# A change to a kernel

A Trainium2 kernel in raw Bass. Each change is traced through the code before it is run; then its result is given, and at the end why.

## The inputs

From the reference program:

~~~python
D_MODEL = 1024
BATCH = 1
SEQ = 256
DEPTH = 2
D_FF = 2816
DN_HEADS = 4
DN_HEAD_DIM = 128
DN_KEY_DIM = DN_HEADS * DN_HEAD_DIM
DN_VAL_DIM = DN_HEADS * DN_HEAD_DIM
DN_CONV = 4
DN_CHUNK = 64
CV_CHANNELS = 512
CV_KERNEL = 31
MLA_HEADS = 4
MLA_Q_LORA = 384
MLA_KV_LORA = 256
MLA_NOPE = 128
MLA_ROPE = 64
MLA_V = 128
ATTN_BLOCK = 128
ROPE_THETA = 10000.0
N_BRANCHES = 3
DEEPNORM_ALPHA = (2 * DEPTH) ** 0.25
DEEPNORM_BETA = (8 * DEPTH) ** -0.25
NORM_EPS = 1e-5
IN_SIZES = (DN_KEY_DIM, DN_KEY_DIM, DN_VAL_DIM, DN_VAL_DIM, DN_HEADS, DN_HEADS,
            2 * CV_CHANNELS, MLA_Q_LORA, MLA_KV_LORA, MLA_ROPE, N_BRANCHES * D_MODEL)
D_IN = sum(IN_SIZES)
N_MIXERS = 2
CONV_WIDTH = 3
ATTN_GROUPS = ((128, 1), (512, 4), (2048, 16))
N_GROUPS = len(ATTN_GROUPS)
HEADS_PER_GROUP = 5
HEAD_DIM = 64
ATTN_WIDTH = N_GROUPS * HEADS_PER_GROUP * HEAD_DIM
N_EXPERTS = 8
TOP_K = 2
D_FF_EXPERT = 2816
RMS_EPS = 1e-6
N_EVEN = (DEPTH + 1) // 2
N_ODD = DEPTH // 2
def setup_inputs(seed=0):
    out = dict(first_inputs(seed))
    for name, value in second_inputs(seed + 1).items():
        if name != "x":
            out[name + "_2"] = value
    return out
def setup_inputs(seed=0):
    import zlib
    import numpy as np
    out = dict(_drawn_inputs(seed))
    spreads = {}
    factors = {'b_gate': 8.0,
     'dn_a_log': 2.888,
     'dn_norm_w': 18.223,
     'cv_glu_b': 7.794,
     'cv_dw_b': 6.033,
     'cv_ln_g': 8.0,
     'cv_ln_b': 8.0,
     'cv_b_pw2': 4.579,
     'mla_q_norm_w': 8.0,
     'mla_kv_norm_w': 8.0}
    for name, (base, spread) in spreads.items():
        noise = np.random.default_rng([zlib.crc32(name.encode()), seed]).standard_normal(out[name].shape)
        drawn = base * np.exp(spread * noise) if base else spread * noise
        out[name] = jnp.asarray(drawn.astype(out[name].dtype))
    for name, factor in factors.items():
        out[name] = (out[name] * factor).astype(out[name].dtype)
    return out
~~~

## The kernel

This version passes the check below. Parts that the changes do not touch are left out, as marked.

~~~python
from contextlib import ExitStack
import numpy as np
import concourse.bass as bass
from concourse import mybir
F32 = mybir.dt.float32
I32 = mybir.dt.int32
ALU = mybir.AluOpType
ACT = mybir.ActivationFunctionType
AX = mybir.AxisListType
P = 128
SEQ, D, DEPTH = 256, 1024, 2
TT = SEQ // P
KD = D // P
FF, FSTEP = 2816, 256
NS = FF // FSTEP
FB = FSTEP // P
HEADS, HD, CHUNK = 4, 128, 64
CV, TAPS = 512, 31
CB = CV // P
QL, KVL, NOPE, ROPE, VD = 384, 256, 128, 64, 128
HALF = ROPE // 2
QB, KVB = QL // P, KVL // P
ALPHA = (2 * DEPTH) ** 0.25
LN_EPS, RMS_EPS, L2_EPS = 1e-5, 1e-6, 1e-6
MLA_SCALE = (NOPE + ROPE) ** -0.5
DN_SCALE = HD ** -0.5
MASKED = -1e30
C_Z, C_GLU, C_CQ, C_KR, C_GATE = 1536, 2056, 3080, 3720, 3784
PANEL = 512
GATE_PANELS = 3 * D // PANEL
AH, AD, AG, AJ = 15, 64, 3, 5
AW = AH * AD
A_SCALE = AD ** -0.5
DILATIONS = (1, 4, 16)
NE = 8
MOD_UNITS = 12
MOD_COLS = 3 * D // MOD_UNITS
FFN_LAYER = 2 * NS
MIX_USES = 20
LN_LAYER = 3
ROW_GATE, ROW_CONV, ROW_GLU, ROW_DWB, ROW_LNG, ROW_LNB, ROW_PW, ROW_QN, ROW_KVN, ROWS = (
    0, 24, 72, 80, 84, 88, 92, 100, 103, 105)
TWO_PI = 2 * np.pi
ROUND = 1.5 * 2.0 ** 23
PI_A = 6.28125
PI_B = float((np.array(TWO_PI - PI_A, np.float32).view(np.int32) & np.int32(-4096)).view(np.float32))
PI_C = float(np.float32(TWO_PI - PI_A - PI_B))
PI_SAFE = 3.1415925
MIXER_PANELS = (
# ... lines 50 to 61 left out
SECOND_PANELS = (
# ... lines 63 to 69 left out
PANEL_WORDS = max(sum(-(-rows // P) * cols for _, rows, cols in [(m, r, c) for m, _, r, _, c in pieces])
                  for _, pieces in MIXER_PANELS + SECOND_PANELS)
def landed(use):
    return 16 * sum(len(MIXER_PANELS[u][1]) for u in range(use % 2, use + 1, 2))
LANDED_LAYER = [landed(MIX_USES - 2), landed(MIX_USES - 1)]
def landed_second(use):
    return DEPTH * LANDED_LAYER[use % 2] + 16 * sum(len(SECOND_PANELS[u][1]) for u in range(use % 2, use + 1, 2))
def build(nc, a, out):
    with ExitStack() as ctx:
        def sb(name, shape, dt=F32):
            return ctx.enter_context(nc.sbuf_tensor(name, shape, dt))
        def sem(name):
            return ctx.enter_context(nc.semaphore(name))
        def v3(tile, at, *dims):
            n = int(np.prod(dims))
            piece = tile[:, at:at + n]
            if len(dims) == 1:
                return piece
            names = "abcd"[:len(dims)]
            return piece.rearrange(f"p ({' '.join(names)}) -> p {' '.join(names)}", **dict(zip(names, dims)))
        gate_w = sb("gate_w", [P, KD, FSTEP])
        up_w = sb("up_w", [P, KD, FSTEP])
# ... lines 92 to 94 left out
        mod_sum = sb("mod_sum", [P, 3 * D])
        H = sb("H", [P, TT, D])
        HT = sb("HT", [P, KD, SEQ])
        ffn_tmp = sb("ffn_tmp", [P, 2 * FB * SEQ])
# ... lines 99 to 104 left out
        ones = sb("ones", [P, P])
        causal = sb("causal", [P, P])
        prefix = sb("prefix", [P, P])
# ... lines 108 to 114 left out
        mod_col = sb("mod_col", [P, 2 * DEPTH * 24])
# ... lines 116 to 123 left out
        small = sb("small", [P, 328])
        arena = sb("arena", [P, 21552])
        banks = ctx.enter_context(nc.psum_tensor("banks", [P, 8, 512], F32))
        acc = banks[:, 0:4, :].rearrange("p (t n) c -> p t (n c)", t=TT)
        sig = v3(ffn_tmp, 0, FB, SEQ)
        act_t = v3(ffn_tmp, FB * SEQ, FB, SEQ)
# ... lines 130 to 180 left out
        x_norm = v3(arena, 0, TT, D)
# ... lines 182 to 192 left out
        a_o = v3(arena, 19584, TT, AW)
        a_oT = v3(arena, 9728, KD, SEQ)
        a_t = v3(mod_sum, 0, 2, AW)
        a_t2 = v3(mod_unit, 0, 2, AW)
        diag = v3(mod_unit, 0, KD, P)
        experts_sum = v3(arena, 2048, TT, D)
        gate_row = row_g
        log_g, beta = small[:, 0:8], small[:, 8:16]
        cum, total, chunk_total = small[:, 16:24], small[:, 24:32], small[:, 32:48]
        logits = v3(small, 48, TT, 8)
        soft_x, soft_n = small[:, 64:72], small[:, 72:80]
        tok_sum, tok_scale = small[:, 80:96], small[:, 96:112]
        k_scale, dec_scale, chunk_e = small[:, 112:120], small[:, 120:128], small[:, 128:144]
# ... lines 206 to 212 left out
        mod_scale = small[:, 300:308]
        a_neg, a_sum, a_up, a_coef, a_low = small[:, 0:30], small[:, 32:62], small[:, 64:94], small[:, 96:126], small[:, 126:136]
        r_log, r_first, r_eq, r_second = v3(small, 136, TT, NE), small[:, 152:154], v3(small, 156, TT, NE), small[:, 172:174]
        r_top, r_hot1, r_hot2 = small[:, 174:176], v3(small, 176, TT, NE), v3(small, 192, TT, NE)
        r_exp, r_w1, r_rest, r_rank = small[:, 208:210], small[:, 210:212], v3(small, 212, TT, NE), small[:, 232:240]
        route = small[:, 256:272]
        setup_in, setup_row = sem("setup_in"), sem("setup_row")
        const_ready, setup_done, setup_turned = sem("const_ready"), sem("setup_done"), sem("setup_turned")
        pos_ready, col_ready, angle_ready, rope_ready = sem("pos_ready"), sem("col_ready"), sem("angle_ready"), sem("rope_ready")
        gate_in, up_in, down_in, mod_in = sem("gate_in"), sem("up_in"), sem("down_in"), sem("mod_in")
        gate_done, up_done, down_done = sem("gate_done"), sem("up_done"), sem("down_done")
        silu_done, act_ready, mod_used = sem("silu_done"), sem("act_ready"), sem("mod_used")
        mod_summed, mod_col_done = sem("mod_summed"), sem("mod_col_done")
# ... lines 226 to 258 left out
        diag_ready, grow_done, grow_ready, conv_ready = sem("diag_ready"), sem("grow_done"), sem("grow_ready"), sem("conv_ready")
        a_rotated, a_turned, a_qk_ready = sem("a_rotated"), sem("a_turned"), sem("a_qk_ready")
        a_scored, a_masked, a_max, a_exp = sem("a_scored"), sem("a_masked"), sem("a_max"), sem("a_exp")
        a_pT_done, a_pT_ready, a_o_done, a_o_ready = sem("a_pT_done"), sem("a_pT_ready"), sem("a_o_done"), sem("a_o_ready")
        a_oT_done, a_oT_ready = sem("a_oT_done"), sem("a_oT_ready")
        route_done, route_exp, route_ready = sem("route_done"), sem("route_exp"), sem("route_ready")
        acc_free, out_ready, stored = sem("acc_free"), sem("out_ready"), sem("stored")
        block = ctx.enter_context(nc.Block())
        @block.sync
        def _(sp):
            def row(ap):
                return ap.to_broadcast([P, ap.shape[-1]])
            def ffn_loads(gate, up, down, n, mod=None, extra=None):
                def loads(s, c, j):
                    sp.wait_ge(gate_done, n + s + 1)
                    sp.dma_start(gate_w[:], gate[:, :, c]).then_inc(gate_in, 16)
                    sp.wait_ge(up_done, n + s + 1)
                    sp.dma_start(up_w[:], up[:, :, c]).then_inc(up_in, 16)
                    if mod is not None:
                        mod_load(s, c)
                    sp.wait_ge(down_done, n + s + 1)
                    sp.dma_start(down_w[:], down[:, j, :]).then_inc(down_in, 16)
                def mod_load(s, c):
                    source, m = mod
                    sp.wait_ge(mod_used, m * MOD_UNITS + s + 1)
                    sp.dma_start(mod_w, source[:, :, c]).then_inc(mod_in, 16)
                for s in (0, 1):
                    loads(s, slice(s * FSTEP, (s + 1) * FSTEP), slice(s * FB, (s + 1) * FB))
                if extra is not None:
                    extra()
                with sp.Fori(2, NS) as s:
                    loads(s, bass.ds(s * FSTEP, FSTEP), bass.ds(s * FB, FB))
                if mod is not None:
                    mod_load(NS, slice(NS * MOD_COLS, 3 * D))
            def by_k(ap):
                return ap.rearrange("(k p) n -> p k n", p=P)
            def of_layer(name, l):
                w = a[name][bass.ds(l, 1)]
                return w.rearrange("o (k p) n -> p (o k) n", p=P)
            def panel_load(pieces, use, parity, l=None):
                sp.wait_ge(panel_used, use + 1)
                at = 0
                for name, r0, nr, c0, cols in pieces:
                    k = -(-nr // P)
                    src = a[name][bass.ds(l, 1), r0:r0 + nr, c0:c0 + cols] if l is not None else a[name][0:1, r0:r0 + nr, c0:c0 + cols]
                    if nr % P:
                        dst = panel[parity][0:nr, at:at + cols]
                        src = src.rearrange("o p n -> p (o n)")
                    else:
                        dst = v3(panel[parity], at, k, cols)
                        src = src.rearrange("o (k p) n -> p (o k) n", p=P)
                    sp.dma_start(dst, src).then_inc(panel_in[parity], 16)
                    at += k * cols
            def norm_loads(which, l):
                sp.dma_start(row_g[:], row(a[which + "_g"][bass.ds(l, 1), :])).then_inc(norm_in, 16)
                sp.dma_start(row_b[:], row(a[which + "_b"][bass.ds(l, 1), :])).then_inc(norm_in, 16)
            def param_loads(l):
                def to(at, n, name, pat, **kw):
                    sp.dma_start(rows[at:at + n, 0, :], a[name][bass.ds(l, 1)].rearrange(pat, **kw)).then_inc(param_in, 16)
# ... lines 318 to 326 left out
                sp.dma_start(rows[0:TAPS * CB, 1, :],
                             a["cv_dw_w"][bass.ds(l, 1)].rearrange("o j (b p) -> (o j b) p", p=P)).then_inc(param_in, 16)
                sp.dma_start(norm_row[:], row(a["dn_norm_w"][bass.ds(l, 1), :])).then_inc(param_in, 16)
                sp.dma_start(head_rows[:, 0:HEADS], row(a["dn_a_log"][bass.ds(l, 1), :])).then_inc(param_in, 16)
                sp.dma_start(head_rows[:, HEADS:], row(a["dn_dt_bias"][bass.ds(l, 1), :])).then_inc(param_in, 16)
            sp.dma_start(H[:], a["x"][0].rearrange("(t p) d -> p t d", p=P)).then_inc(setup_in, 16)
            sp.dma_start(rows[0:96, 0, :], a["mod_b_2"].rearrange("i j (b p) -> (i j b) p", p=P)).then_inc(setup_row, 16)
# ... lines 334 to 343 left out
                def first_extra():
                    param_loads(l)
                    norm_loads("ln1", l)
# ... lines 347 to 352 left out
                ffn_loads(of_layer("ffn2_w_gate", l), of_layer("ffn2_w_up", l), of_layer("ffn2_w_down", l), n + NS,
                          (mod[:, 1].rearrange("o (k p) n -> p (o k) n", p=P), l * 2 + 1), lambda: norm_loads("ln3", l))
            for use, (name, pieces) in enumerate(SECOND_PANELS):
                panel_load(pieces, DEPTH * MIX_USES + use, use % 2)
                if name == "conv_out" and use == 7:
                    ffn_loads(by_k(a["ffn_w_gate_2"][0]), by_k(a["ffn_w_up_2"][0]), by_k(a["ffn_w_down_2"][0]), DEPTH * FFN_LAYER)
            with sp.Fori(0, NE) as e:
                expert = [a[name][0, bass.ds(e, 1)].rearrange("o (k p) n -> p (o k) n", p=P)
                          for name in ("moe_w_gate_2", "moe_w_up_2", "moe_w_down_2")]
                ffn_loads(*expert, DEPTH * FFN_LAYER + NS + e * NS)
            sp.wait_ge(norm_done, DEPTH * LN_LAYER * TT)
            sp.dma_start(row_b[:], row(a["final_g_2"].rearrange("(o d) -> o d", o=1))).then_inc(norm_in, 16)
            for t in range(TT):
                sp.wait_ge(out_ready, t + 1)
                sp.dma_start(out[0, t * P:(t + 1) * P, :], H[:, t, :]).then_inc(stored, 16)
            sp.wait_ge(stored, 16 * TT)
        @block.gpsimd
        def _(pool):
            def keep(tile, op, pattern, base, step, fill):
                pool.drain()
                nc.gpsimd.affine_select(out=tile, in_=tile, pattern=pattern, compare_op=op, fill=fill, base=base,
                                        channel_multiplier=step)
            for tile, value in ((ident, 0.0), (ones, 1.0), (causal, 0.0), (prefix, 1.0), (strict, 1.0), (same, 1.0),
                                (in_chunk, 0.0), (level, 1.0)):
                nc.gpsimd.memset(tile[:], value)
            nc.gpsimd.memset(glu_pad[:, :, 0:32], 0.0)
            for j in range(HALF):
                nc.gpsimd.memset(small[:, 160 + j:161 + j], float(np.float32(10000.0) ** np.float32(-j / HALF)))
            keep(ident[:], ALU.not_equal, [[-1, P]], 0, 1, 1.0)
            keep(causal[:], ALU.is_ge, [[-1, P]], 0, 1, MASKED)
            keep(prefix[:], ALU.is_ge, [[1, P]], 0, -1, 0.0)
            keep(strict[:], ALU.is_ge, [[-1, P]], -1, 1, 0.0)
            for i in range(6):
                b = 1 << i
                m = P // (2 * b)
                tile = level[:, i, :].rearrange("p (m s r) -> p m s r", s=2, r=b)
                keep(tile, ALU.is_ge, [[-2 * b, m], [0, 2], [0, b]], -b, 1, 0.0)
                keep(tile, ALU.is_ge, [[2 * b, m], [0, 2], [0, b]], 2 * b - 1, -1, 0.0)
            pool.drain()
            nc.gpsimd.memset(prefix[0:CHUNK, CHUNK:], 0.0)
            pool.drain()
            nc.gpsimd.memset(strict[CHUNK:, 0:CHUNK], 0.0)
            pool.drain()
            nc.gpsimd.memset(same[0:CHUNK, CHUNK:], 0.0)
            pool.drain()
            nc.gpsimd.memset(same[CHUNK:, 0:CHUNK], 0.0)
            for half in range(2):
                pool.drain()
                nc.gpsimd.memset(in_chunk[half * CHUNK:(half + 1) * CHUNK, half, :], 1.0)
            pool.drain()
            for i in range(6):
                b = 1 << i
                nc.gpsimd.memset(level[:, i, :].rearrange("p (m s r) -> p m s r", s=2, r=b)[:, :, 1, :], 0.0)
            pool.drain().then_inc(const_ready, 1)
            pool.wait_ge(angle_ready, 1)
            nc.gpsimd.memset(band[:, 0, :, :], 0.0)
            keep(band[:, 0, 1, :], ALU.is_ge, [[1, P]], 0, -1, MASKED)
            for g in range(AG):
                for i in (0, 2):
                    keep(band[:, g, i, :], ALU.is_ge, [[-1, P]], 0, 1, MASKED)
            pool.drain().then_inc(setup_done, 1)
            with pool.Fori(0, DEPTH) as l:
                pool.wait_ge(z_taken, l + 1)
                z = z_tok.rearrange("p t (h v) -> p (t h) v", h=HEADS)
                nc.gpsimd.tensor_tensor(z, z, norm_row[:].rearrange("p (o v) -> p o v", o=1).to_broadcast([P, TT * HEADS, HD]),
                                        ALU.mult).then_inc(z_scaled, 1)
                pool.wait_ge(lower_ready, l + 1)
                for i in range(1, 6):
                    if i > 1:
                        pool.wait_ge(turn_done, l * 10 + 2 * (i - 1))
                    nc.gpsimd.tensor_tensor(part.rearrange("p t h c -> p (t h) c"), lower.rearrange("p t h c -> p (t h) c"),
                                            level[:, i:i + 1, :].to_broadcast([P, TT * HEADS, P]), ALU.mult).then_inc(part_ready, 1)
        mm = nc.tensor.matmul
        def turn(out, tile):
            k = tile.shape[0]
            return nc.tensor.transpose(out, tile, ident[0:k, 0:k])
        def ffn_gate(pe, n, s):
            pe.wait_ge(gate_in, (n + s) * 16 + 16)
            pe.wait_ge(silu_done, n + s + 1)
            for f in range(FB):
                for k in range(KD):
                    last = mm(banks[:, 4, f * SEQ:(f + 1) * SEQ], gate_w[:, k, f * P:(f + 1) * P], HT[:, k, :],
                              start=k == 0, stop=k == KD - 1)
            last.then_inc(gate_done, 1)
        def ffn_up(pe, n, s):
            pe.wait_ge(up_in, (n + s) * 16 + 16)
            for f in range(FB):
                for k in range(KD):
                    last = mm(banks[:, 5, f * SEQ:(f + 1) * SEQ], up_w[:, k, f * P:(f + 1) * P], HT[:, k, :],
                              start=k == 0, stop=k == KD - 1)
            last.then_inc(up_done, 1)
        def ffn_down(pe, n, s, first=False, final=False):
            pe.wait_ge(down_in, (n + s) * 16 + 16)
            pe.wait_ge(act_ready, n + s + 2)
            for f in range(FB):
                for t in range(TT):
                    for c in range(2):
                        last = mm(banks[:, 2 * t + c, :], act_t[:, f, t * P:(t + 1) * P], down_w[:, f, c * 512:(c + 1) * 512],
                                  start=first and f == 0, stop=final and f == FB - 1)
            last.then_inc(down_done, 1)
        def ffn_pe(pe, n, ht, acc_wait=None):
            pe.wait_ge(ht_ready, ht)
            ffn_gate(pe, n, 0)
            ffn_up(pe, n, 0)
            ffn_gate(pe, n, 1)
            if acc_wait is not None:
                pe.wait_ge(acc_free, acc_wait)
            ffn_down(pe, n, 0, first=True)
            ffn_up(pe, n, 1)
            with pe.Fori(2, NS) as s:
                ffn_gate(pe, n, s)
                ffn_down(pe, n, s - 1)
                ffn_up(pe, n, s)
            ffn_down(pe, n, NS - 1, final=True)
        def mod_pe(pe, m):
            pe.wait_ge(mod_summed, m + 1)
            for b in range(24):
                last = mm(banks[:, 4, b:b + 1], mod_sum[:, b * P:(b + 1) * P], ones[:, 0:1], start=True, stop=True)
            last.then_inc(mod_col_done, 1)
        def turn_h(pe, done=None):
            for t in range(TT):
                if done is not None:
                    pe.wait_ge(norm_done, done + t + 1)
                for half in range(2):
                    for j in range(4):
                        b = 4 * half + j
                        last = turn(banks[:, (6, 4)[t] + half, j * P:(j + 1) * P], H[:, t, b * P:(b + 1) * P])
                    last.then_inc(turned, 1)
        act_fn = nc.scalar.activation
        def ffn_act(act, n):
            def silu(s):
                act.wait_ge(gate_done, n + s + 2)
                act.wait_ge(act_ready, n + s + 1)
                act_fn(sig.rearrange("p f t -> p (f t)"), banks[:, 4, :], ACT.Silu).then_inc(silu_done, 1)
            silu(0)
            with act.Fori(1, NS) as s:
                silu(s)
        def std_act(act, m, eps):
            act.wait_ge(var_ready, m)
            act_fn(spread[:, :, 0], moments[:, :, 1], ACT.Sqrt, bias=eps).then_inc(std_ready, 1)
        def ht_act(act, before):
            for i in range(4):
                t, half = i // 2, i % 2
                act.wait_ge(turned, before + i + 1)
                act_fn(HT[:, 4 * half:4 * half + 4, t * P:(t + 1) * P],
                       banks[:, (6, 4)[t] + half, :].rearrange("p (b c) -> p b c", b=4), ACT.Copy).then_inc(ht_ready, 1)
        tt, ts, stt = nc.vector.tensor_tensor, nc.vector.tensor_scalar, nc.vector.scalar_tensor_tensor
        def wide(ap, *dims):
            if len(dims) == 2:
                return ap.rearrange("p (a o) -> p a o", o=1).to_broadcast([P, *dims])
            return ap.rearrange("p (a b o) -> p a b o", b=dims[1], o=1).to_broadcast([P, *dims])
        def mod_vec(dve, m, j, cols):
            dve.wait_ge(mod_in, (m * MOD_UNITS + j) * 16 + 16)
            ts(mod_sum[:, cols], mod_w[:, 0, :], misc_col[:, 0:1], None, ALU.mult)
            for k in range(1, KD):
                dve.drain()
                stt(mod_sum[:, cols], mod_w[:, k, :], misc_col[:, k:k + 1], mod_sum[:, cols], ALU.mult, ALU.add)
            dve.drain().then_inc(mod_used, 1)
        def ffn_vec(dve, n, m=None):
            def act_step(s):
                dve.wait_ge(silu_done, n + s + 2)
                dve.wait_ge(up_done, n + s + 2)
                tt(act_t.rearrange("p f t -> p (f t)"), sig.rearrange("p f t -> p (f t)"), banks[:, 5, :],
                   ALU.mult).then_inc(act_ready, 1)
            act_step(0)
            if m is not None:
                mod_vec(dve, m, 0, slice(0, MOD_COLS))
            with dve.Fori(1, NS) as s:
                act_step(s)
                if m is not None:
                    mod_vec(dve, m, s, bass.ds(s * MOD_COLS, MOD_COLS))
            if m is not None:
                mod_vec(dve, m, NS, slice(NS * MOD_COLS, 3 * D))
                dve.drain().then_inc(mod_summed, 1)
        def layer_norm(dve, m, scale, mod=None):
            for t in range(TT):
                stt(H[:, t, :], H[:, t, :], scale, acc[:, t, :], ALU.mult, ALU.add)
# ... lines 530 to 551 left out
            def panel_ready(use):
                pe.wait_ge(panel_in[use % 2], l * LANDED_LAYER[use % 2] + landed(use))
                return panel[use % 2]
            def pair_bank(i):
                if i >= 4:
                    pe.wait_ge(pair_taken, l * 23 + i - 3)
                return banks[:, 4 + i % 4, :]
            def project(tile, c, bank, half):
                for k in range(KD):
                    last = mm(bank[:, half * SEQ:(half + 1) * SEQ], tile[:, k, c:c + P], HT[:, k, :], start=k == 0, stop=k == KD - 1)
                return last
            def projection(use, first_pair):
                tile = v3(panel_ready(use), 0, KD, PANEL)
                for j in range(2):
                    bank = pair_bank(first_pair + j)
                    for half in range(2):
                        last = project(tile, (2 * j + half) * P, bank, half)
                    last.then_inc(pair_done, 1)
                    if j == 1:
                        pe.drain().then_inc(panel_used, 1)
# ... lines 572 to 698 left out
            def out_pairs(tile, src, kb, j, y, need, count):
                pe.wait_ge(need, count)
                for half in range(2):
                    b = 2 * j + half
                    for k in range(kb):
                        last = mm(banks[:, 4 + j, half * SEQ:(half + 1) * SEQ], tile[:, k, b * P:(b + 1) * P], src[:, k, :],
                                  start=k == 0, stop=k == kb - 1)
                last.then_inc(y_done, 1)
# ... lines 707 to 826 left out
            def copy(out, src):
                return act_fn(out, src, ACT.Copy)
            def flat(ap):
                return ap.rearrange("p a b -> p (a b)")
            def gate_pair(i):
                act.wait_ge(pair_done, l * 22 + i)
                for half in range(2):
                    b = 2 * (i - 11) + half
                    last = act_fn(gates[:, b, :], banks[:, 4 + i % 4, half * SEQ:(half + 1) * SEQ], ACT.Sigmoid,
                                  bias=pcol[:, ROW_GATE + b:ROW_GATE + b + 1])
                last.then_inc(pair_taken, 1)
# ... lines 838 to 977 left out
            def one(ap):
                return ap.rearrange("p (o c) -> p o c", o=1)
            def th(ap):
                return ap.rearrange("p (t h) -> p t h", t=TT)
# ... lines 982 to 1148 left out
            def merge(j, first_y, first_gate):
                dve.wait_ge(y_done, l * 12 + first_y + j + 1)
                tt(branch, banks[:, 4 + j, :].rearrange("p (a b) -> p a b", a=2), gates[:, first_gate + 2 * j:first_gate + 2 * j + 2, :], ALU.mult)
                dve.drain()
                m = merged[:, 2 * j:2 * j + 2, :]
                tt(m, m, branch, ALU.add).then_inc(y_merged, 1)
                dve.drain()
# ... lines 1156 to 1197 left out
        NORMS = DEPTH * LN_LAYER
        FFN2 = DEPTH * FFN_LAYER
        PAIRS, TAKEN = DEPTH * 22, DEPTH * 23
        @block.tensor
        def _(pe):
# ... lines 1203 to 1238 left out
            def panel_ready(use):
                pe.wait_ge(panel_in[use % 2], landed_second(use))
                return panel[use % 2]
# ... lines 1242 to 1332 left out
            pe.drain().then_inc(mix_done, 1)
            norm_pe(3)
            for t in range(TT):
                for k in range(KD):
                    last = mm(banks[:, 6, t * NE:(t + 1) * NE], HT[:, k, t * P:(t + 1) * P], router[:, k, :], start=k == 0, stop=k == KD - 1)
            last.then_inc(route_done, 1)
            with pe.Fori(0, NE) as e:
                ffn_pe(pe, FFN2 + NS + e * NS, 4 * (NORMS + 5), acc_wait=e + 1)
        @block.scalar
        def _(act):
            act.drain().then_inc(silu_done, 1)
            ht_act(act, 0)
            act.wait_ge(setup_turned, 1)
            act_fn(mod_bias[:], banks[:, 0, 0:P], ACT.Copy)
            act_fn(misc_col[:, 0:8], banks[:, 0, P:P + 8], ACT.Silu)
            act_fn(misc_col[:, 8:32], banks[:, 0, P + 8:P + 32], ACT.Copy)
            act_fn(small[:, 320:324], banks[:, 0, 160:164], ACT.Copy).then_inc(col_ready, 1)
            act.wait_ge(angle_ready, 1)
            act_fn(sine.rearrange("p s t c -> p (s t c)"), arena[:, 0:P], ACT.Sin)
# ... lines 1352 to 1363 left out
            def rms_act(j):
                act.wait_ge(var_ready, NORMS + 1 + j)
                for t in range(TT):
                    act_fn(x_norm[:, t, :], H[:, t, :], ACT.Square, accum_out=moments[:, t, 1:2])
                act.drain()
                act_fn(spread[:, :, 0], moments[:, :, 1], ACT.Sqrt, scale=1.0 / D, bias=RMS_EPS).then_inc(std_ready, 1)
            def norm_act(j):
                rms_act(j)
                for q in range(4):
                    act.wait_ge(turned, 4 * (NORMS + 1 + j) + q + 1)
                    for half in range(2):
                        b = 2 * q + half
                        last = act_fn(HT[:, b, :], banks[:, 4 + q, half * SEQ:(half + 1) * SEQ], ACT.Identity,
                                      scale=mod_scale[:, b:b + 1], bias=mod_col[:, 24 * j + b:24 * j + b + 1])
                    last.then_inc(ht_ready, 1)
                act.wait_ge(grow_done, j + 1)
                for i in range(2):
                    last = act_fn(gate_row[:, i * 512:(i + 1) * 512], banks[:, i, :], ACT.Copy)
                last.then_inc(grow_ready, 1)
            norm_act(0)
            for i in range(8):
                act.wait_ge(pair_done, PAIRS + i + 1)
                dst = b_conv if i < 4 else c_conv
                act_fn(dst[:, 2 * (i % 4):2 * (i % 4) + 2, :], banks[:, 4 + i % 4, :].rearrange("p (a b) -> p a b", a=2), ACT.Copy).then_inc(pair_taken, 1)
            norm_act(1)
            ffn_act(act, FFN2)
            norm_act(2)
            for i in range(12):
# ... lines 1392 to 1394 left out
                dst = a_qk[:, t, use * PANEL:use * PANEL + cols] if i < 8 else a_v[:, t, (use - 4) * cols:(use - 3) * cols]
                act_fn(dst, banks[:, 4 + i % 4, 0:cols], ACT.Copy).then_inc(pair_taken, 1)
            def blocks_act(dst, bank, q):
                if q < 3:
                    return act_fn(dst[:, 2 * q:2 * q + 2, :], banks[:, bank, :].rearrange("p (a b) -> p a b", a=2), ACT.Copy)
                act_fn(dst[:, 6, :], banks[:, bank, 0:SEQ], ACT.Copy)
                return act_fn(dst[0:AW % P, 7, :], banks[0:AW % P, bank, SEQ:], ACT.Copy)
# ... lines 1402 to 1412 left out
            for q in range(4):
                act.wait_ge(a_oT_done, q + 1)
                blocks_act(a_oT, 4 + q, q).then_inc(a_oT_ready, 1)
            norm_act(3)
            act.wait_ge(route_exp, 1)
            act_fn(r_exp, r_exp, ACT.Exp).then_inc(route_exp, 1)
            with act.Fori(0, NE) as e:
                ffn_act(act, FFN2 + NS + e * NS)
            rms_act(4)
        @block.vector
        def _(dve):
            for s in (act_ready, mod_used, acc_free):
                dve.drain().then_inc(s, 1)
            dve.wait_ge(setup_row, 112)
            nc.vector.tensor_copy(small[0:2 * TT, 192:192 + P], small[0:2 * TT, 0:P].bitcast(I32)).then_inc(pos_ready, 1)
            dve.wait_ge(const_ready, 1)
            dve.wait_ge(col_ready, 1)
            angle, other, turns = arena[:, 0:P], arena[:, P:2 * P], arena[:, 2 * P:3 * P]
# ... lines 1431 to 1483 left out
            def residual(j, src):
                dve.wait_ge(grow_ready, j + 1)
                for t in range(TT):
                    tt(x_norm[:, t, :], src[:, t, :], gate_row[:], ALU.mult)
                dve.drain()
                for t in range(TT):
                    tt(H[:, t, :], H[:, t, :], x_norm[:, t, :], ALU.add)
# ... lines 1491 to 1567 left out
            last.then_inc(a_o_ready, 1)
            dve.wait_ge(mix_done, DEPTH + 2)
            residual(2, acc)
            norm_vec(3)
# ... lines 1572 to 1578 left out
            def first_largest(src, top, hot):
                nc.vector.tensor_reduce(top, src, AX.X, ALU.max)
                dve.drain()
                tt(r_eq, src, wide(top, TT, NE), ALU.is_equal)
                dve.drain()
                tt(r_eq, r_eq, rank, ALU.mult)
                dve.drain()
                nc.vector.tensor_reduce(r_top, r_eq, AX.X, ALU.max)
                dve.drain()
                tt(hot, r_eq, wide(r_top, TT, NE), ALU.is_equal)
                dve.drain()
            first_largest(r_log, r_first, r_hot1)
            stt(r_rest, r_hot1, -3e38, r_log, ALU.mult, ALU.add)
            dve.drain()
            first_largest(r_rest, r_second, r_hot2)
            tt(r_exp, r_second, r_first, ALU.subtract).then_inc(route_exp, 1)
            dve.wait_ge(route_exp, 2)
            ts(r_w1, r_exp, 1.0, None, ALU.add)
            dve.drain()
            nc.vector.reciprocal(r_w1, r_w1)
            dve.drain()
            tt(r_exp, r_exp, r_w1, ALU.mult)
            tt(r_hot1, r_hot1, wide(r_w1, TT, NE), ALU.mult)
            dve.drain()
            tt(r_hot2, r_hot2, wide(r_exp, TT, NE), ALU.mult)
            dve.drain()
            tt(v3(small, 256, TT, NE), r_hot1, r_hot2, ALU.add)
            dve.drain()
            with dve.Fori(0, NE) as e:
                n = FFN2 + NS + e * NS
                ffn_vec(dve, n)
                dve.wait_ge(down_done, n + NS + 1)
                for t in range(TT):
                    stt(experts_sum[:, t, :], acc[:, t, :], small[:, bass.ds(256 + t * NE + e, 1)], experts_sum[:, t, :], ALU.mult, ALU.add)
                dve.drain().then_inc(acc_free, 1)
            residual(3, experts_sum)
            dve.drain().then_inc(var_ready, 1)
            dve.wait_ge(std_ready, NORMS + 5)
            nc.vector.reciprocal(spread[:, :, 1], spread[:, :, 0])
            dve.wait_ge(norm_in, NORMS * 32 + 16)
            dve.drain()
            for t in range(TT):
                stt(H[:, t, :], H[:, t, :], spread[:, t, 1:2], row_b[:], ALU.mult, ALU.mult).then_inc(out_ready, 1)
_INS = ['x', 'positions', 'ln1_g', 'ln1_b', 'ffn1_w_gate', 'ffn1_w_up', 'ffn1_w_down', 'w_in', 'b_gate', 'dn_conv_w',
        'dn_a_log', 'dn_dt_bias', 'dn_norm_w', 'dn_w_o', 'cv_glu_b', 'cv_dw_w', 'cv_dw_b', 'cv_ln_g', 'cv_ln_b',
# ... lines 1624 to 1627 left out
def kernel(**inputs):
# ... lines 1629 to 1634 left out
    for name in _INS:
        v = _np.ascontiguousarray(inputs[name])
        arrays[f"in_{name}_dram"] = v
        args[name] = nc.dram_tensor(f"in_{name}_dram", v.shape, _mybir.dt.from_np(v.dtype), kind="ExternalInput").ap()
    out = nc.dram_tensor("out_0_dram", (1, SEQ, D), F32, kind="ExternalOutput").ap()
# ... lines 1640 to 1643 left out
~~~

## The check

Each version is built for the chip and then run in the instruction-level simulator with its race detector on. The run must end, and the outputs must be finite and agree with the reference within bounds. A version can fail by a data race, a semaphore race, a deadlock, NaN or inf, wrong values, a read of memory that it has not written, or a refusal by the build. The simulator fills memory that was never written with NaN and refuses most reads of bytes that still belong to an earlier tile.

## Change 1, to the kernel above

~~~diff
--- before.py
+++ after.py
@@ -33,6 +33,7 @@
 A_SCALE = AD ** -0.5
 DILATIONS = (1, 4, 16)
 NE = 8
+ITEMS = 16
 MOD_UNITS = 12
 MOD_COLS = 3 * D // MOD_UNITS
 FFN_LAYER = 2 * NS
@@ -196,6 +197,18 @@
         a_t2 = v3(mod_unit, 0, 2, AW)
         diag = v3(mod_unit, 0, KD, P)
         experts_sum = v3(arena, 2048, TT, D)
+        pick = v3(arena, 4096, TT, P)
+        weigh = v3(arena, 4352, TT, P)
+        weighT = v3(arena, 4608, TT, P)
+        slot_out = v3(arena, 4864, D)
+        item_hot, item_tmp = v3(mod_sum, 0, ITEMS, NE), v3(mod_sum, 128, ITEMS, NE)
+        item_slot, item_gate = v3(mod_sum, 256, TT, ITEMS), v3(mod_sum, 288, TT, ITEMS)
+        item_expert, item_pass = mod_sum[:, 320:336], mod_sum[:, 360:376]
+        passes, first_item, end_item = mod_sum[:, 336:344], mod_sum[:, 344:352], mod_sum[:, 352:360]
+        count_up = mod_sum[:, 384:512]
+        token_rank = v3(mod_sum, 512, TT, NE)
+        counts, more = mod_sum[:, 528:536], mod_sum[:, 536:544]
+        plan = mod_sum[:, 544:544 + ITEMS + 1].bitcast(I32)
         gate_row = row_g
         log_g, beta = small[:, 0:8], small[:, 8:16]
         cum, total, chunk_total = small[:, 16:24], small[:, 24:32], small[:, 32:48]
@@ -216,6 +229,7 @@
         r_top, r_hot1, r_hot2 = small[:, 174:176], v3(small, 176, TT, NE), v3(small, 192, TT, NE)
         r_exp, r_w1, r_rest, r_rank = small[:, 208:210], small[:, 210:212], v3(small, 212, TT, NE), small[:, 232:240]
         route = small[:, 256:272]
+        chosen = v3(small, 272, TT, NE)
         setup_in, setup_row = sem("setup_in"), sem("setup_row")
         const_ready, setup_done, setup_turned = sem("const_ready"), sem("setup_done"), sem("setup_turned")
         pos_ready, col_ready, angle_ready, rope_ready = sem("pos_ready"), sem("col_ready"), sem("angle_ready"), sem("rope_ready")
@@ -262,7 +276,11 @@
         a_pT_done, a_pT_ready, a_o_done, a_o_ready = sem("a_pT_done"), sem("a_pT_ready"), sem("a_o_done"), sem("a_o_ready")
         a_oT_done, a_oT_ready = sem("a_oT_done"), sem("a_oT_ready")
         route_done, route_exp, route_ready = sem("route_done"), sem("route_exp"), sem("route_ready")
-        acc_free, out_ready, stored = sem("acc_free"), sem("out_ready"), sem("stored")
+        chosen_ready, counted, plan_ready = sem("chosen_ready"), sem("counted"), sem("plan_ready")
+        pick_ready, gathered, x_ready = sem("pick_ready"), sem("gathered"), sem("x_ready")
+        weigh_ready, weigh_turned, weigh_taken = sem("weigh_ready"), sem("weigh_turned"), sem("weigh_taken")
+        slots_done, slots_taken, scattered, sum_done = sem("slots_done"), sem("slots_taken"), sem("scattered"), sem("sum_done")
+        out_ready, stored = sem("out_ready"), sem("stored")
         block = ctx.enter_context(nc.Block())
         @block.sync
         def _(sp):
@@ -356,10 +374,13 @@
                 panel_load(pieces, DEPTH * MIX_USES + use, use % 2)
                 if name == "conv_out" and use == 7:
                     ffn_loads(by_k(a["ffn_w_gate_2"][0]), by_k(a["ffn_w_up_2"][0]), by_k(a["ffn_w_down_2"][0]), DEPTH * FFN_LAYER)
-            with sp.Fori(0, NE) as e:
+            sp.wait_ge(plan_ready, 1)
+            items = sp.value_load(plan[0:1, ITEMS:ITEMS + 1], min_val=1, max_val=ITEMS - 1)
+            with sp.Fori(0, items) as i:
+                e = sp.value_load(plan[0:1, bass.ds(i, 1)], min_val=0, max_val=NE - 1)
                 expert = [a[name][0, bass.ds(e, 1)].rearrange("o (k p) n -> p (o k) n", p=P)
                           for name in ("moe_w_gate_2", "moe_w_up_2", "moe_w_down_2")]
-                ffn_loads(*expert, DEPTH * FFN_LAYER + NS + e * NS)
+                ffn_loads(*expert, DEPTH * FFN_LAYER + NS + i * NS)
             sp.wait_ge(norm_done, DEPTH * LN_LAYER * TT)
             sp.dma_start(row_b[:], row(a["final_g_2"].rearrange("(o d) -> o d", o=1))).then_inc(norm_in, 16)
             for t in range(TT):
@@ -426,37 +447,35 @@
         def turn(out, tile):
             k = tile.shape[0]
             return nc.tensor.transpose(out, tile, ident[0:k, 0:k])
-        def ffn_gate(pe, n, s):
+        def ffn_gate(pe, n, s, width=SEQ):
             pe.wait_ge(gate_in, (n + s) * 16 + 16)
             pe.wait_ge(silu_done, n + s + 1)
             for f in range(FB):
                 for k in range(KD):
-                    last = mm(banks[:, 4, f * SEQ:(f + 1) * SEQ], gate_w[:, k, f * P:(f + 1) * P], HT[:, k, :],
+                    last = mm(banks[:, 4, f * width:(f + 1) * width], gate_w[:, k, f * P:(f + 1) * P], HT[:, k, 0:width],
                               start=k == 0, stop=k == KD - 1)
             last.then_inc(gate_done, 1)
-        def ffn_up(pe, n, s):
+        def ffn_up(pe, n, s, width=SEQ):
             pe.wait_ge(up_in, (n + s) * 16 + 16)
             for f in range(FB):
                 for k in range(KD):
-                    last = mm(banks[:, 5, f * SEQ:(f + 1) * SEQ], up_w[:, k, f * P:(f + 1) * P], HT[:, k, :],
+                    last = mm(banks[:, 5, f * width:(f + 1) * width], up_w[:, k, f * P:(f + 1) * P], HT[:, k, 0:width],
                               start=k == 0, stop=k == KD - 1)
             last.then_inc(up_done, 1)
-        def ffn_down(pe, n, s, first=False, final=False):
+        def ffn_down(pe, n, s, first=False, final=False, width=SEQ):
             pe.wait_ge(down_in, (n + s) * 16 + 16)
             pe.wait_ge(act_ready, n + s + 2)
             for f in range(FB):
-                for t in range(TT):
+                for t in range(width // P):
                     for c in range(2):
                         last = mm(banks[:, 2 * t + c, :], act_t[:, f, t * P:(t + 1) * P], down_w[:, f, c * 512:(c + 1) * 512],
                                   start=first and f == 0, stop=final and f == FB - 1)
             last.then_inc(down_done, 1)
-        def ffn_pe(pe, n, ht, acc_wait=None):
+        def ffn_pe(pe, n, ht):
             pe.wait_ge(ht_ready, ht)
             ffn_gate(pe, n, 0)
             ffn_up(pe, n, 0)
             ffn_gate(pe, n, 1)
-            if acc_wait is not None:
-                pe.wait_ge(acc_free, acc_wait)
             ffn_down(pe, n, 0, first=True)
             ffn_up(pe, n, 1)
             with pe.Fori(2, NS) as s:
@@ -464,6 +483,38 @@
                 ffn_down(pe, n, s - 1)
                 ffn_up(pe, n, s)
             ffn_down(pe, n, NS - 1, final=True)
+        def gather_pe(pe, i):
+            pe.wait_ge(pick_ready, i + 1)
+            pe.wait_ge(sum_done, i * 2 + 2)
+            for b in range(KD):
+                for t in range(TT):
+                    last = mm(banks[:, 6 + b // 4, (b % 4) * P:(b % 4 + 1) * P], x_norm[:, t, b * P:(b + 1) * P], pick[:, t, :],
+                              start=t == 0, stop=t == TT - 1)
+            last.then_inc(gathered, 1)
+        def expert_pe(pe, n, i):
+            pe.wait_ge(x_ready, i + 1)
+            ffn_gate(pe, n, 0, P)
+            ffn_up(pe, n, 0, P)
+            pe.wait_ge(weigh_ready, i + 1)
+            for t in range(TT):
+                last = turn(banks[:, 2, t * P:(t + 1) * P], weigh[:, t, :])
+            last.then_inc(weigh_turned, 1)
+            ffn_gate(pe, n, 1, P)
+            ffn_down(pe, n, 0, first=True, width=P)
+            ffn_up(pe, n, 1, P)
+            with pe.Fori(2, NS) as s:
+                ffn_gate(pe, n, s, P)
+                ffn_down(pe, n, s - 1, width=P)
+                ffn_up(pe, n, s, P)
+            gather_pe(pe, i + 1)
+            ffn_down(pe, n, NS - 1, final=True, width=P)
+            pe.wait_ge(slots_taken, i + 1)
+            pe.wait_ge(weigh_taken, i + 1)
+            pe.wait_ge(x_ready, i + 2)
+            for t in range(TT):
+                for c in range(2):
+                    last = mm(banks[:, (2, 6)[t] + c, :], weighT[:, t, :], slot_out[:, c * 512:(c + 1) * 512], start=True, stop=True)
+                last.then_inc(scattered, 1)
         def mod_pe(pe, m):
             pe.wait_ge(mod_summed, m + 1)
             for b in range(24):
@@ -479,12 +530,14 @@
                         last = turn(banks[:, (6, 4)[t] + half, j * P:(j + 1) * P], H[:, t, b * P:(b + 1) * P])
                     last.then_inc(turned, 1)
         act_fn = nc.scalar.activation
-        def ffn_act(act, n):
+        def ffn_act(act, n, width=SEQ, between=None):
             def silu(s):
                 act.wait_ge(gate_done, n + s + 2)
                 act.wait_ge(act_ready, n + s + 1)
-                act_fn(sig.rearrange("p f t -> p (f t)"), banks[:, 4, :], ACT.Silu).then_inc(silu_done, 1)
+                act_fn(ffn_tmp[:, 0:FB * width], banks[:, 4, 0:FB * width], ACT.Silu).then_inc(silu_done, 1)
             silu(0)
+            if between is not None:
+                between()
             with act.Fori(1, NS) as s:
                 silu(s)
         def std_act(act, m, eps):
@@ -508,11 +561,11 @@
                 dve.drain()
                 stt(mod_sum[:, cols], mod_w[:, k, :], misc_col[:, k:k + 1], mod_sum[:, cols], ALU.mult, ALU.add)
             dve.drain().then_inc(mod_used, 1)
-        def ffn_vec(dve, n, m=None):
+        def ffn_vec(dve, n, m=None, width=SEQ):
             def act_step(s):
                 dve.wait_ge(silu_done, n + s + 2)
                 dve.wait_ge(up_done, n + s + 2)
-                tt(act_t.rearrange("p f t -> p (f t)"), sig.rearrange("p f t -> p (f t)"), banks[:, 5, :],
+                tt(act_t[:, :, 0:width], v3(ffn_tmp, 0, FB, width), banks[:, 5, 0:FB * width].rearrange("p (f t) -> p f t", f=FB),
                    ALU.mult).then_inc(act_ready, 1)
             act_step(0)
             if m is not None:
@@ -1336,8 +1389,19 @@
                 for k in range(KD):
                     last = mm(banks[:, 6, t * NE:(t + 1) * NE], HT[:, k, t * P:(t + 1) * P], router[:, k, :], start=k == 0, stop=k == KD - 1)
             last.then_inc(route_done, 1)
-            with pe.Fori(0, NE) as e:
-                ffn_pe(pe, FFN2 + NS + e * NS, 4 * (NORMS + 5), acc_wait=e + 1)
+            pe.wait_ge(chosen_ready, 1)
+            for t in range(TT):
+                mm(banks[:, 7, t * NE:(t + 1) * NE], prefix[:], chosen[:, t, :], start=True, stop=t == 0)
+                if t:
+                    mm(banks[:, 7, t * NE:(t + 1) * NE], ones[:], chosen[:, 0, :], start=False, stop=True)
+            for t in range(TT):
+                mm(banks[:, 7, 16:16 + NE], ones[:], chosen[:, t, :], start=t == 0, stop=t == TT - 1)
+            mm(banks[:, 6, 0:P], ones[:], prefix[:], start=True, stop=True).then_inc(counted, 1)
+            pe.wait_ge(plan_ready, 1)
+            items = pe.value_load(plan[0:1, ITEMS:ITEMS + 1], min_val=1, max_val=ITEMS - 1)
+            gather_pe(pe, 0)
+            with pe.Fori(0, items) as i:
+                expert_pe(pe, FFN2 + NS + i * NS, i)
         @block.scalar
         def _(act):
             act.drain().then_inc(silu_done, 1)
@@ -1416,12 +1480,30 @@
             norm_act(3)
             act.wait_ge(route_exp, 1)
             act_fn(r_exp, r_exp, ACT.Exp).then_inc(route_exp, 1)
-            with act.Fori(0, NE) as e:
-                ffn_act(act, FFN2 + NS + e * NS)
+            def gathered_act(i):
+                act.wait_ge(gathered, i + 1)
+                for b in range(KD):
+                    last = act_fn(HT[:, b, 0:P], banks[:, 6 + b // 4, (b % 4) * P:(b % 4 + 1) * P], ACT.Identity,
+                                  scale=mod_scale[:, b:b + 1], bias=mod_col[:, 72 + b:73 + b])
+                last.then_inc(x_ready, 1)
+            act.wait_ge(plan_ready, 1)
+            items = act.value_load(plan[0:1, ITEMS:ITEMS + 1], min_val=1, max_val=ITEMS - 1)
+            gathered_act(0)
+            with act.Fori(0, items) as i:
+                def weigh_act():
+                    act.wait_ge(weigh_turned, i + 1)
+                    act_fn(weighT.rearrange("p t c -> p (t c)"), banks[:, 2, 0:SEQ], ACT.Copy).then_inc(weigh_taken, 1)
+                n = FFN2 + NS + i * NS
+                ffn_act(act, n, P, weigh_act)
+                gathered_act(i + 1)
+                act.wait_ge(down_done, n + NS + 1)
+                for c in range(2):
+                    last = act_fn(slot_out[:, c * 512:(c + 1) * 512], banks[:, c, :], ACT.Copy)
+                last.then_inc(slots_taken, 1)
             rms_act(4)
         @block.vector
         def _(dve):
-            for s in (act_ready, mod_used, acc_free):
+            for s in (act_ready, mod_used):
                 dve.drain().then_inc(s, 1)
             dve.wait_ge(setup_row, 112)
             nc.vector.tensor_copy(small[0:2 * TT, 192:192 + P], small[0:2 * TT, 0:P].bitcast(I32)).then_inc(pos_ready, 1)
@@ -1592,6 +1674,9 @@
             dve.drain()
             first_largest(r_rest, r_second, r_hot2)
             tt(r_exp, r_second, r_first, ALU.subtract).then_inc(route_exp, 1)
+            nc.vector.memset(prefix[0:CHUNK, CHUNK:], 1.0)
+            tt(chosen, r_hot1, r_hot2, ALU.add)
+            dve.drain().then_inc(chosen_ready, 1)
             dve.wait_ge(route_exp, 2)
             ts(r_w1, r_exp, 1.0, None, ALU.add)
             dve.drain()
@@ -1604,13 +1689,71 @@
             dve.drain()
             tt(v3(small, 256, TT, NE), r_hot1, r_hot2, ALU.add)
             dve.drain()
-            with dve.Fori(0, NE) as e:
-                n = FFN2 + NS + e * NS
-                ffn_vec(dve, n)
-                dve.wait_ge(down_done, n + NS + 1)
-                for t in range(TT):
-                    stt(experts_sum[:, t, :], acc[:, t, :], small[:, bass.ds(256 + t * NE + e, 1)], experts_sum[:, t, :], ALU.mult, ALU.add)
-                dve.drain().then_inc(acc_free, 1)
+            dve.wait_ge(counted, 1)
+            nc.vector.tensor_copy(count_up, banks[:, 6, 0:P])
+            nc.vector.tensor_copy(counts, banks[:, 7, 16:16 + NE])
+            tt(token_rank.rearrange("p t e -> p (t e)"), banks[:, 7, 0:TT * NE], chosen.rearrange("p t e -> p (t e)"), ALU.mult)
+            dve.drain()
+            ts(passes, counts, 0.0, None, ALU.is_gt)
+            ts(more, counts, float(P), None, ALU.is_gt)
+            dve.drain()
+            tt(passes, passes, more, ALU.add)
+            dve.drain()
+            nc.vector.tensor_copy(end_item, passes)
+            for e in range(1, NE):
+                dve.drain()
+                tt(end_item[:, e:e + 1], end_item[:, e:e + 1], end_item[:, e - 1:e], ALU.add)
+            dve.drain()
+            tt(first_item, end_item, passes, ALU.subtract)
+            def by_item(ap):
+                return ap.rearrange("p (i o) -> p i o", o=1).to_broadcast([P, ITEMS, NE])
+            def by_expert(ap):
+                return ap.rearrange("p (o e) -> p o e", o=1).to_broadcast([P, ITEMS, NE])
+            def pick_expert(out_, src):
+                tt(item_tmp, item_hot, by_expert(src), ALU.mult)
+                dve.drain()
+                nc.vector.tensor_reduce(out_, item_tmp, AX.X, ALU.add)
+                dve.drain()
+            tt(item_tmp, by_item(count_up[:, 0:ITEMS]), by_expert(end_item), ALU.is_gt)
+            dve.drain()
+            nc.vector.tensor_reduce(item_expert, item_tmp, AX.X, ALU.add)
+            dve.drain()
+            nc.vector.tensor_copy(plan[:, 0:ITEMS], item_expert)
+            nc.vector.tensor_copy(plan[:, ITEMS:], end_item[:, NE - 1:])
+            dve.drain().then_inc(plan_ready, 1)
+            ts(item_expert, item_expert, 1.0, None, ALU.add)
+            dve.drain()
+            tt(item_hot, by_item(item_expert), by_expert(count_up[:, 0:NE]), ALU.is_equal)
+            dve.drain()
+            pick_expert(item_pass, first_item)
+            tt(item_pass, count_up[:, 0:ITEMS], item_pass, ALU.subtract)
+            dve.drain()
+            ts(item_pass, item_pass, -1.0, -float(P), ALU.add, ALU.mult)
+            for t in range(TT):
+                pick_expert(item_slot[:, t, :], token_rank[:, t, :])
+                tt(item_slot[:, t, :], item_slot[:, t, :], item_pass, ALU.add)
+                pick_expert(item_gate[:, t, :], route[:, t * NE:(t + 1) * NE])
+            def pick_vec(i):
+                for t in range(TT):
+                    last = ts(pick[:, t, :], count_up, mod_sum[:, bass.ds(256 + t * ITEMS + i, 1)], None, ALU.is_equal)
+                last.then_inc(pick_ready, 1)
+            dve.drain().then_inc(sum_done, 2)
+            items = dve.value_load(plan[0:1, ITEMS:ITEMS + 1], min_val=1, max_val=ITEMS - 1)
+            pick_vec(0)
+            with dve.Fori(0, items) as i:
+                n = FFN2 + NS + i * NS
+                gate_col = [mod_sum[:, bass.ds(288 + t * ITEMS + i, 1)] for t in range(TT)]
+                dve.wait_ge(x_ready, i + 1)
+                for t in range(TT):
+                    last = ts(weigh[:, t, :], count_up, mod_sum[:, bass.ds(256 + t * ITEMS + i, 1)], gate_col[t], ALU.is_equal, ALU.mult)
+                last.then_inc(weigh_ready, 1)
+                pick_vec(i + 1)
+                ffn_vec(dve, n, width=P)
+                for t in range(TT):
+                    dve.wait_ge(scattered, i * 2 + t + 1)
+                    b = (2, 6)[t]
+                    tt(experts_sum[:, t, :], experts_sum[:, t, :], banks[:, b:b + 2, :].rearrange("p b c -> p (b c)"), ALU.add).then_inc(sum_done, 1)
+                dve.drain()
             residual(3, experts_sum)
             dve.drain().then_inc(var_ready, 1)
             dve.wait_ge(std_ready, NORMS + 5)
~~~

### Trace

1. The diff, in order.
 - `ITEMS = 16`. New views: `pick`, `weigh`, `weighT`, `slot_out` in arena 4096–5888; plan tables in `mod_sum` 0–561; `chosen` in `small` 272–288.
 - Semaphores: `acc_free` goes; `chosen_ready`, `counted`, `plan_ready`, `pick_ready`, `gathered`, `x_ready`, `weigh_*`, `slots_*`, `scattered`, `sum_done` come.
 - SP: loops over `items`, loaded from `plan`, and loads expert `e` for each item.
 - PE helpers: `ffn_gate`, `ffn_up`, `ffn_down` gain `width`; `gather_pe` (banks 6, 7) and `expert_pe` (banks 0–7) are new.
 - ACT and DVE helpers: `ffn_act`, `ffn_vec` gain `width`; `between` runs after the first silu.
 - PE main: counts into banks 7 and 6, then the item loop.
 - ACT main: `gathered_act`, `weigh_act`, the copy to `slot_out`.
 - DVE main: `chosen`, the plan, `pick_vec`, the item loop with the sums.

2. Do the new views overlap? `x_norm` is arena 0–2048 and `experts_sum` 2048–4096. `pick` runs to 4352, `weigh` to 4608, `weighT` to 4864 and `slot_out` to 5888. These are disjoint, inside 21552. In `mod_sum`, `item_slot` is 256–288, `item_gate` 288–320, `item_expert` 320–336, `passes`, `first_item`, `end_item` 336–360, `item_pass` 360–376, `count_up` 384–512, `token_rank` 512–528, `counts`, `more` 528–544, `plan` 544–561. No overlap. `chosen` at 272–288 stays below `mod_scale` at 300.

3. Is the count phase ordered? `chosen` is written and then `dve.drain().then_inc(chosen_ready, 1)`; PE has `pe.wait_ge(chosen_ready, 1)`. The `memset` of `prefix` precedes the same drain. PE's bank 6 write comes after DVE read the logits, since `chosen` descends from them. The last matmul carries `counted`; matmuls complete in program order by the Trainium skill's TensorE page, so bank 7 is finished as well when DVE passes `wait_ge(counted, 1)`.

4. Is any new operand illegal? `token_rank` multiplies one PSUM input by `chosen` in SBUF; the sum takes one PSUM input spanning two banks; weights and `pick` come from SBUF. DVE, not Pool, reads PSUM. Gather writes 128 columns per matmul, and scatter 512 fp32, one bank. No objection arises from these lines.

5. Do the plan's chained operations have drains? `passes` and `more` are followed by `dve.drain()`; the running sum drains before each add; `pick_expert` drains after both steps. The last `item_slot` add is followed by drains inside `pick_expert` for the gate. `dve.drain().then_inc(sum_done, 2)` closes the block. The dependencies are covered.

6. Index limits: `pick_vec(i + 1)` reaches column 256 + 16 + 15 = 287 if `items` = 15, inside `item_slot`. The maximum number of passes for 512 picks over 8 experts stays below 16: each expert needs a second pass only above 128 tokens, and at most three can exceed 128. Fine.

7. First trip, before the loop. DVE sets `sum_done` = 2 and `pick_vec(0)` sets `pick_ready` = 1. PE calls `gather_pe(pe, 0)`: `pe.wait_ge(pick_ready, 1)` holds, `pe.wait_ge(sum_done, i * 2 + 2)` asks for 2 and holds. `gathered` = 1; ACT writes HT and `x_ready` = 1.

8. Item 0 on DVE: `wait_ge(x_ready, 1)`, `weigh`, `weigh_ready` = 1; `pick_vec(1)` makes `pick_ready` = 2; `ffn_vec` begins. Is overwriting `pick` safe? ACT raised `x_ready` after `gathered` = 1, so PE had finished reading it.

9. Item 0 on PE: gate 0, up 0, the two turns into bank 2, gate 1, down 0, up 1, then trips s = 2..10. In trip s, `ffn_gate` needs `silu_done` n + s + 1 and `ffn_down(s - 1)` needs `act_ready` n + s + 1. ACT's silu(s) needs `gate_done` n + s + 2 and `act_ready` n + s + 1, where the feeding `act_step(s - 1)` waits for `up_done` n + s + 1, the up of slice s - 1. Could `weigh_act` between silu 0 and 1 stop this? PE issues the turns before gate 1 and they need only `weigh_ready`, already 1. The loop therefore proceeds to up 10. SP's loads for slice 10 wait on `down_done` n + 10, given by slice 8's down with the unit offset from before, so the FFN part flows.

10. Then `gather_pe(pe, i + 1)` with i = 0. `pick_ready` must be 2: it is. `sum_done` must be `(i + 1) * 2 + 2` = 4. Who brings it from 2 to 4? The only other increment is in the DVE loop: `tt(experts_sum[:, t, :], ...).then_inc(sum_done, 1)`, twice per item. For item 0 these sit behind `dve.wait_ge(scattered, i * 2 + t + 1)`, that is 1 and 2.

11. Who raises `scattered`? Only `last.then_inc(scattered, 1)` at the end of `expert_pe`, after `gather_pe(pe, i + 1)` in the same PE stream. The PE is held at the wait for 4, so it never issues `ffn_down(pe, n, NS - 1, ...)` or the scatter. Can anything let it through? The preset is 2, not 4; no other line in the new code touches this newly declared semaphore, and its uses can lie only in lines the diff prints. The PE pulls LDWEIGHTS ahead, but matmuls keep program order, and a wait is not passed over.

12. The others at that point: DVE finishes `act_step(10)`, then sits at `scattered` ≥ 1. ACT finishes silu 10 and sits in `gathered_act(1)` at `gathered` ≥ 2. SP, in item 1's loads, waits for counts PE will not raise. The cycle is PE → `sum_done` → DVE → `scattered` → PE. For a middle item i it would be the same: 2i + 2 available, 2i + 4 asked.

13. Does this depend on data? `items` is at least 1, so trip 0 always runs and always contains this call. It does not depend on timing either.

14. Remaining places. `rms_act(4)` overwrites `x_norm` only after `var_ready`, which follows the loop. Scatter t = 1 uses banks 6, 7 after `x_ready` i + 2, when ACT has read the next gather. `norm_pe` and `norm_vec` are partly left out, so their bank use before the count phase is not settled here; no printed line shows a conflict.

15. Weighing: the race, bounds and operand checks produced nothing on the printed lines. The wait in `gather_pe` is off by one item against its preset, and it stops the first item on every schedule. The forecast is a hang in the expert loop, with PE waiting for `sum_done` = 4 while it stays at 2.

Verdict before the run: it deadlocks (chance of passing: 3 in 100).

### Result

The version deadlocked.

~~~text
DeadlockException: Deadlock detected!
simulate(): machine quiescent with 49 timeline(s) still parked — deadlock:
  core 0 I-3660: parked on SemWait { wait: SyncWait { sync_type: semaphore, id: 246, ant_name: Some("sum_done"), wait_mode: sem_ge_reg, wait_value: None, wait_reg: Some("PE_tmp_3657") }, receive_overhead_ns: 29 }
  core 0 I-4385: parked on SemWait { wait: SyncWait { sync_type: semaphore, id: 238, ant_name: Some("gathered"), wait_mode: sem_ge_reg, wait_value: None, wait_reg: Some("Activation_tmp_4382") }, receive_overhead_ns: 8 }
[cut]
~~~

## Trying a fix

Steps 10 to 12 found it. The parked PE wait I-3660 on `sum_done` is `gather_pe(pe, i + 1)` asking for 4 with 2 raised; I-4385 is ACT's wait on `gathered`. The rest of the message is cut. Gather i + 1 needs only the sums through item i - 1, count `i * 2 + 2`.

~~~diff
--- before.py
+++ after.py
@@ -486,5 +486,4 @@
         def gather_pe(pe, i):
             pe.wait_ge(pick_ready, i + 1)
-            pe.wait_ge(sum_done, i * 2 + 2)
             for b in range(KD):
                 for t in range(TT):
@@ -507,4 +506,5 @@
                 ffn_down(pe, n, s - 1, width=P)
                 ffn_up(pe, n, s, P)
+            pe.wait_ge(sum_done, i * 2 + 2)
             gather_pe(pe, i + 1)
             ffn_down(pe, n, NS - 1, final=True, width=P)
~~~

In item i the preset and earlier sums give exactly 2i + 2, so PE proceeds, and banks 6 and 7 are free of the previous scatter's reader. The first gather keeps `plan_ready` and `pick_ready`, which follow DVE's reads of the counts. Sums of item i follow its scatter, hence the wait, so they cannot race with it. The remaining risk is a fault that the hang hid, in the plan's values or in left-out lines such as `norm_vec`. Chance of passing: 87 in 100.

The patched version passed the check.

The run confirms that the cycle is gone and that the hang hid no second fault; it says nothing of other inputs, and the patched version was not run on a chip. The patch cures the fault and gives up no part of the change. The moved wait holds nothing back: DVE raises `weigh_ready` i + 1 after item i - 1's sums, and PE waits for that earlier. No other printed place needs mending.

## Why change 1 failed

A wait may count only increments whose issue does not depend on what follows that wait on its own queue. The rule comes from the code: PE issues its instructions in order, and the scatter that DVE needs stands behind the gather.

Before the change the same pattern was sound: trip e asked `acc_free` for e + 1, made of one preset and one increment per earlier trip.

A chip would hang too: by the code no engine could raise `sum_done` to 4. Not run on a chip.

The trace in hindsight. The forecast was right, by the real cause; steps 10 and 11 decided it, and step 12's picture of PE and ACT holds.

Step 9 is false in "SP's loads for slice 10 wait on `down_done` n + 10, given by slice 8's down": SP's own line before the `down_w` load is `sp.wait_ge(down_done, n + s + 1)`, so n + 11, given by slice 9's down, which PE issues in trip 10. The flow still holds. Step 14 left `norm_pe` and `norm_vec` open and called them partly left out; only calls of `norm_pe` and `norm_vec` are printed, and both definitions are left out whole. The patched version keeps those lines and passed.

To carry over. When a helper is called one item ahead inside a loop, put the advanced index into each of its waits and check that the issue of the increments asked for does not depend on what follows the call on the same queue.
